# A change to a kernel

A Trainium2 kernel in raw Bass. Each change is traced through the code before it is run; then its result is given, and at the end why.

## The inputs

From the reference program:

~~~python
D_MODEL = 2048
BATCH = 1
SEQ = 256
DEPTH = 1
GRID_W = 64
CTX_LEN = 256
EPS = 1e-6
A_WIDTH = D_MODEL // 2
A_HEAD = 64
A_HEADS = A_WIDTH // A_HEAD
A_DECAY_RANK = 64
A_ICLR_RANK = 64
A_LN_EPS = 64e-5
B_WIDTH = D_MODEL // 2
B_HEADS = 4
B_KEY = B_WIDTH // 2
B_DK = B_KEY // B_HEADS
B_DV = B_WIDTH // B_HEADS
B_GATE_RANK = 16
B_GATE_NORM = 16.0
B_CHUNK = 64
IN_SIZES = (3 * A_WIDTH, A_WIDTH, 2 * A_DECAY_RANK, 2 * A_ICLR_RANK,
            B_KEY, B_KEY, B_WIDTH, B_WIDTH, 2 * B_GATE_RANK, D_MODEL, D_MODEL)
P_IN = 3 * A_WIDTH + A_WIDTH + 2 * A_DECAY_RANK + 2 * A_ICLR_RANK + 2 * B_KEY + 2 * B_WIDTH + 2 * B_GATE_RANK + 2 * D_MODEL
_first_inputs = first_inputs
_narrow_inputs = first_inputs
DEPTH_2 = 2
HEAD_DIM = 128
ROPE_THETA = 10000.0
NORM_EPS = 1e-6
A_HEADS_2 = 8
A_WIDTH_2 = A_HEADS_2 * HEAD_DIM
DIL_CONFIGS = ((128, 1), (512, 4), (2048, 16))
B_VDIM = 2 * HEAD_DIM
B_WIDTH_2 = B_HEADS * B_VDIM
Q_BLOCK = 128
C_HEADS = D_MODEL // HEAD_DIM
def setup_inputs(seed=0):
    out = dict(first_inputs(seed))
    for name, value in second_inputs(seed + 1).items():
        if name != "x":
            out[name + "_2"] = value
    return out
def setup_inputs(seed=0):
    import zlib
    import numpy as np
    out = dict(_drawn_inputs(seed))
    spreads = {}
    factors = {'norm_ab_2': 4.393, 'subln_ab_2': 8.0, 'norm_c_2': 8.0, 'final_norm_2': 2.84}
    for name, (base, spread) in spreads.items():
        noise = np.random.default_rng([zlib.crc32(name.encode()), seed]).standard_normal(out[name].shape)
        drawn = base * np.exp(spread * noise) if base else spread * noise
        out[name] = __import__('jax').numpy.asarray(drawn.astype(out[name].dtype))
    for name, factor in factors.items():
        out[name] = (out[name] * factor).astype(out[name].dtype)
    return out
~~~

## The kernel

This version passes the check below. Parts that the changes do not touch are left out, as marked.

~~~python
import itertools
import math
from contextlib import ExitStack
import concourse.bass as bass
from concourse import mybir
F32 = mybir.dt.float32
F32R = mybir.dt.float32r
ALU = mybir.AluOpType
ACT = mybir.ActivationFunctionType
AX = mybir.AxisListType
P = 128
T = 256
KT = 16
UK = 8
RING = 4
LEAD = 3
# ... lines 17 to 20 left out
PAIRS = 8
# ... lines 22 to 25 left out
U_LORA, U_PAIR, U_GLA, U_MERGE, U_OUT, U_HEAD, U_DIFF = 6, 8, 12, 6, 2, 8, 16
S_LORA = 0
S_PAIR = S_LORA + U_LORA
S_GLA = S_PAIR + U_PAIR * PAIRS
# ... lines 30 to 56 left out
def build(nc, stream, xT, par, pair_par, gk_w, consts, consts2, outT):
    ctx = ExitStack()
    with ctx:
# ... lines 60 to 63 left out
        raw = [sb(f"raw{r}", UK * P).ap().rearrange("p (k n) -> p k n", k=UK) for r in range(RING)]
        whi = [sb(f"whi{r}", UK * P, F32R).ap().rearrange("p (k n) -> p k n", k=UK) for r in range(RING)]
        wlo = [sb(f"wlo{r}", UK * P, F32R).ap().rearrange("p (k n) -> p k n", k=UK) for r in range(RING)]
# ... lines 67 to 106 left out
        hi_done = sem("hi_done")
        lo_done = sem("lo_done")
        unit_used = sem("unit_used")
        def load_unit(sp, slot, unit):
            sp.dma_start(raw[slot].rearrange("p k n -> p (k n)"), stream[bass.ds(unit, 1)].rearrange("a p n -> (a p) n")
                         if not isinstance(unit, int) else stream[unit]).then_inc(raw_in[slot], 16)
        def split_hi(act, slot, s):
# ... lines 114 to 120 left out
            if not isinstance(s, int) or s >= RING:
                act.wait_ge(unit_used, s - (RING - 1))
            nc.scalar.activation(whi[slot], raw[slot], ACT.Copy).then_inc(hi_done, 1)
        def split_lo(pool, slot, s):
            if not isinstance(s, int):
                i, per, k = s
                s = i * per + k
            pool.wait_ge(hi_done, s + 1)
            if not isinstance(s, int) or s >= RING:
                pool.wait_ge(unit_used, s - (RING - 1))
            nc.gpsimd.tensor_tensor(wlo[slot], raw[slot], whi[slot].bitcast(F32), ALU.subtract).then_inc(lo_done, 1)
        def mm_unit(pe, slot, s, out, sel, k0, first, last):
            pe.wait_ge(lo_done, s + 1)
            ins = None
            for k in range(UK):
                mh, ml = ahi[:, sel, k0 + k, :], alo[:, sel, k0 + k, :]
                nc.tensor.matmul(out, whi[slot][:, k, :], mh, start=first and k == 0, stop=False)
                nc.tensor.matmul(out, whi[slot][:, k, :], ml, start=False, stop=False)
                ins = nc.tensor.matmul(out, wlo[slot][:, k, :], mh, start=False, stop=last and k == UK - 1)
            return ins.then_inc(unit_used, 1)
# ... lines 141 to 147 left out
        def mm_wide(pe, slot, s, bank, hl, k0, first, last, tile_ready=None):
            pe.wait_ge(lo_done, s + 1)
            both_parts = ps[:, bank, :].rearrange("p (b t) -> p b t", b=2)
            ins = None
            for k in range(UK):
                if tile_ready is not None:
                    tile_ready(k0 + k)
                nc.tensor.matmul(both_parts, whi[slot][:, k, :], hl[:, :, k0 + k, :], start=first and k == 0, stop=False)
                ins = nc.tensor.matmul(ps[:, bank, 0:T], wlo[slot][:, k, :], hl[:, 0, k0 + k, :], start=False,
                                       stop=last and k == UK - 1)
            return ins.then_inc(unit_used, 1)
# ... lines 159 to 210 left out
        def sp_mod(sp):
            with sp.Fori(1, U_MOD // DEEP) as i:
# ... lines 213 to 216 left out
        def sp_stream(sp):
            for s in range(U_LORA):
                if s >= RING:
                    sp.wait_ge(lo_done, s - RING + 1)
                load_unit(sp, s % RING, U_MOD + s)
        def sp_loop(sp, base, n):
            with sp.Fori(0, n // RING) as i:
                for r in range(RING):
                    sp.wait_ge(lo_done, i * RING + (base + r - RING + 1))
# ... lines 226 to 231 left out
        def dve_cond(dve):
# ... lines 233 to 241 left out
            nc.vector.tensor_tensor(chl[:, :, 2:4], scond, chl[:, :, 0:2].bitcast(F32), ALU.subtract).then_inc(s_clo, 1)
# ... lines 243 to 254 left out
        def pe_mod(pe):
            pe.wait_ge(s_clo, 1)
            pe.wait_ge(s_sel, 1)
            for m in range(U_MOD):
# ... lines 259 to 264 left out
                else:
                    n = SPLIT.index(m)
                    pe.wait_ge(mod_lo, n + 1)
                    for b in range(2):
                        nc.tensor.matmul(ps[0:4, QBANK[q] + b, :], chl[:, k, :], whi[n % RING][:, 4 * b:4 * b + 4, :],
                                         start=k == 0, stop=False, skip_group_check=True)
                    for b in range(2):
                        ins = nc.tensor.matmul(ps[0:2, QBANK[q] + b, :], chl[:, k, 0:2], wlo[n % RING][:, 4 * b:4 * b + 4, :],
# ... lines 273 to 310 left out
        def dve_hl(dve, k):
            for s in range(2):
                dve.wait_ge(s_xn, 2 * k + s + 1)
                dve.wait_ge(s_hhi, 2 * k + s + 1)
                nc.vector.scalar_tensor_tensor(alo[:, s, k, :], xin[:, s, k, :], mod_v[:, k, s:s + 1],
                                               ahi[:, s, k, :].bitcast(F32), ALU.add, ALU.subtract).then_inc(s_hlo, 1)
        def act_mod(act):
            for m in range(U_MOD):
                if m not in PLAIN:
# ... lines 320 to 323 left out
                    nc.scalar.activation(whi[n % RING].rearrange("p k n -> p (k n)"), mraw[m % DEEP], ACT.Copy)\
# ... lines 325 to 351 left out
        def dve_mod(dve):
            def lora_lo(s):
                dve.wait_ge(hi_done, s + 1)
                nc.vector.tensor_tensor(wlo[s], raw[s], whi[s].bitcast(F32), ALU.subtract).then_inc(lo_done, 1)
            for m in range(U_MOD):
                if m not in PLAIN:
# ... lines 358 to 361 left out
                    nc.vector.tensor_tensor(wlo[n % RING].rearrange("p k n -> p (k n)"), mraw[m % DEEP],
                                            whi[n % RING].rearrange("p k n -> p (k n)").bitcast(F32), ALU.subtract)\
# ... lines 364 to 385 left out
        def pool_mod(pool):
            pool.wait_ge(lo_done, 3)
            split_lo(pool, 3, 3)
        s_lcp = sem("s_lcp")
        def pe_lora(pe):
            def step(kt, t, slot, k):
                out = ps[:, 2 + t, :]
                nc.tensor.matmul(out, whi[slot][:, k, :], ahi[:, :, kt, :], start=kt == 0, stop=False)
                nc.tensor.matmul(out, whi[slot][:, k, :], alo[:, :, kt, :], start=False, stop=False)
                return nc.tensor.matmul(out, wlo[slot][:, k, :], ahi[:, :, kt, :], start=False, stop=kt == KT - 1)
            pe.wait_ge(lo_done, 3)
            for k in range(UK):
                pe.wait_ge(s_hlo, 2 * k + 2)
                for t in range(3):
                    ins = step(k, t, t, k)
                    if k == UK - 1:
                        ins.then_inc(unit_used, 1)
                if k == 0:
                    pe_turn(pe, 3)
            for t in range(3):
                pe.wait_ge(lo_done, 4 + t)
# ... lines 407 to 409 left out
                ins.then_inc(unit_used, 1)
        def act_lora(act):
            for s in range(RING, U_LORA + LEAD):
                split_hi(act, s % RING, s)
            act.wait_ge(unit_used, 6)
# ... lines 415 to 417 left out
        def pool_lora(pool):
            for s in range(RING, U_LORA + LEAD):
                split_lo(pool, s % RING, s)
# ... lines 421 to 477 left out
        def pair_unit(j, n):
            return S_PAIR + j * U_PAIR + n
        def sp_pairs(sp):
            for i in range(PAIRS):
                if i < 2:
                    sp.dma_start(params[i], pair_par[i]).then_inc(R["pst_in"].sem, 16)
                for n in range(U_PAIR):
                    s = pair_unit(i, n)
                    sp.wait_ge(lo_done, s - RING + 1)
# ... lines 487 to 505 left out
        def pieces(pe, s, out, sel, k0, per):
            pe.wait_ge(lo_done, s + 1)
            for k in range(UK):
                mh, ml = ahi[:, sel, k0 + k, :], alo[:, sel, k0 + k, :]
                nc.tensor.matmul(out, whi[s % RING][:, k, :], mh, start=k0 + k == 0, stop=False)
                nc.tensor.matmul(out, whi[s % RING][:, k, :], ml, start=False, stop=False)
                ins = nc.tensor.matmul(out, wlo[s % RING][:, k, :], mh, start=False, stop=k0 + k == KT - 1)
                if k == UK - 1:
                    ins.then_inc(unit_used, 1)
                if (k + 1) % per == 0:
                    yield
        def proj(pe, j):
            def tile(n, out, sel, per):
                for u in range(2):
                    yield from pieces(pe, pair_unit(j, n + u), out, sel, UK * u, per)
# ... lines 521 to 558 left out
        def pe_inverse(pe, i, feed):
# ... lines 560 to 644 left out
            for lv in range(1, LEVELS + 1):
                for d in range(2):
                    if lv == 1:
                        R["ev_x"].wait(pe, i * 2 + d + 1)
                    else:
                        R["x_up"].wait(pe, i * 8 + (lv - 2) * 2 + d + 1)
                    apart(pe)
                    for h, a, e, b in cells():
                        m, x = MB[side(b), d, cell(h, a, e)], X[side(b), cell_x(d, h, a, e)]
                        if lv < LEVELS:
                            o = (h * 2 + a) * H
                            ins = nc.tensor.matmul(ps[side(e), 2 + 2 * d + b, o:o + H], m, halved(x, lv, d), start=True, stop=True)
# ... lines 657 to 660 left out
                    if lv > 1 or d:
                        R["xt_ev"].wait(pe, i * 10 + (lv - 1) * 2 + d)
# ... lines 663 to 667 left out
                    beside(2 * (lv - 1) + d)
                    if lv == 1 and d and i:
                        R["dsq"].wait(pe, i)
                        nc.tensor.matmul(ps[:, 0, T:], headw, ytmp, start=True, stop=True).then_inc(R["var_mm"].sem, 1)
                for d in range(2):
                    R["xt_ev"].wait(pe, i * 10 + (lv - 1) * 2 + d + 1)
                    R["y_ev"].wait(pe, i * 10 + (lv - 1) * 2 + d + 1)
                    apart(pe)
                    for h, a, b, e in cells():
                        x = XT[side(e), d, cell(h, a, b)]
                        if lv < LEVELS:
                            y = ((b * 2 + h) * 2 + a) * H
                            ins = nc.tensor.matmul(spaced(ps[side(b), 2 + 2 * d + e, :], lv)[:, :, h * 2 + a, :], x,
                                                   YY[side(e), d, y:y + H].rearrange("p (q m) -> p q m", m=1 << lv),
                                                   start=True, stop=True)
                        else:
                            o = ((h * 2 + a) * 2 + b) * H
                            ins = nc.tensor.matmul(ps[side(e), 2 + 2 * d, o:o + H], YY[side(e), d, cell(h, a, b)],
                                                   halved(x, lv, 1 - d).squeeze(1), start=True, stop=True)
                    ins.then_inc(R["x_mm" if lv < LEVELS else "xtf_mm"].sem, 1)
# ... lines 688 to 789 left out
        def act_hi(act, j, n):
            s = pair_unit(j, n)
# ... lines 792 to 804 left out
        def act_pad_k(act, j):
            act.wait_ge(unit_used, pair_unit(j, 2))
# ... lines 807 to 810 left out
        def act_pad_r(act, j):
            act.wait_ge(unit_used, pair_unit(j, 4))
# ... lines 813 to 815 left out
        def act_pad_v(act, j):
            act.wait_ge(unit_used, pair_unit(j, 6))
# ... lines 818 to 849 left out
        def act_inverse(act, i):
            def turned(lv, d):
                R["t_mm"].wait(act, i * 10 + (lv - 1) * 2 + d + 1)
# ... lines 853 to 855 left out
            act.wait_ge(unit_used, pair_unit(i, 8))
# ... lines 857 to 893 left out
                nc.scalar.activation(tok2[:, 512 * d:512 * d + 512], ps[:, 7, :], ACT.Copy).then_inc(R["kt_ok"].sem, 1)
            act_hi(act, i + 1, 4)
            R["zc"].wait(act, i + 1)
            nc.scalar.activation(zs, zt, ACT.Tanh, scale=0.5).then_inc(R["tz"].sem, 1)
            turned(5, 0)
            R["vt_mm"].wait(act, i + 1)
            nc.scalar.activation(VT, ps[:, 7, :].rearrange("p (c f) -> p c f", c=4), ACT.Copy).then_inc(R["vt_ok"].sem, 1)
            turned(5, 1)
        def act_scan(act, i):
            j = i + 1
            def rhs(q):
                R["rhs_mm"].wait(act, i * 8 + q + 1)
                nc.scalar.activation(RR.rearrange("p (h v) -> p h v", h=2), ps[:, 2:4, 0:C], ACT.Copy)\
                    .then_inc(R["rhs_ev"].sem, 1)
            def solved(q):
                R["u_mm"].wait(act, i * 8 + q + 1)
                nc.scalar.activation(UU.rearrange("p (h v) -> p h v", h=2), ps[:, 2:4, C:2 * C], ACT.Copy)\
                    .then_inc(R["u_ev"].sem, 1)
            if j == PAIRS:
                for q in range(8):
                    rhs(q)
                    solved(q)
                    if q % 2 == 0:
                        act_hi(act, j, 5 + q // 2)
                return
            rhs(0)
            act_pad_k(act, j)
            solved(0)
            act_tanh_w(act, j)
            rhs(1)
            act_hi(act, j, 5)
            solved(1)
            act_tanh_a(act, j)
            rhs(2)
            act_pad_r(act, j)
            act_ksq(act, j)
            solved(2)
            act_hi(act, j, 6)
            rhs(3)
            act_norm_ln(act, j)
            solved(3)
            act_norm_exp(act, j)
            act_exp_neg(act, j)
            rhs(4)
            act_exp(act, j)
            solved(4)
            act_hi(act, j, 7)
            rhs(5)
            act_hi(act, j + 1, 0)
            solved(5)
            rhs(6)
            act_pad_v(act, j)
            solved(6)
            act_hi(act, j + 1, 1)
            rhs(7)
            act_hi(act, j + 1, 2)
            solved(7)
        def act_pairs(act):
            R["pad_zero"].wait(act, 3)
            R["kconst"].wait(act, 3)
            act_hi(act, 0, 3)
            act_tanh_w(act, 0)
            act_hi(act, 0, 4)
            act_tanh_a(act, 0)
            act_hi(act, 0, 5)
            act_exp_neg(act, 0)
            act_exp(act, 0)
            act_pad_k(act, 0)
            act_hi(act, 0, 6)
            act_hi(act, 0, 7)
            act_pad_r(act, 0)
            act_ksq(act, 0)
            act_norm_ln(act, 0)
            act_norm_exp(act, 0)
            act_hi(act, 1, 0)
            act_pad_v(act, 0)
            for i in range(PAIRS):
                act_inverse(act, i)
                act_scan(act, i)
        def pool_pairs(pool):
# ... lines 974 to 982 stand in the diff
            return mask.unsqueeze(1).broadcast_to([P, 8, C])
        def conv(dve, j, pad, ctx_pad, out, done, ready, weights):
            R[ready[0]].wait(dve, ready[1])
            n = 9 if ctx_pad is None else 12
            ox = out[:, 0:T].rearrange("p (y x) -> p y x", y=4)
            for k in range(9):
                win = pad[:, k // 3:k // 3 + 4, k % 3:k % 3 + 64]
                w = weights[:, k:k + 1]
                if k == 0:
                    nc.vector.tensor_scalar(ox, win, w, None, ALU.mult).then_inc(R[done].sem, 1)
                else:
                    R[done].wait(dve, j * n + (k if ctx_pad is None else k + max(0, min(k - 1, 3))))
                    nc.vector.scalar_tensor_tensor(ox, win, w, ox, ALU.mult, ALU.add).then_inc(R[done].sem, 1)
                yield
                if ctx_pad is not None and 1 <= k <= 3:
                    win = ctx_pad[:, k - 1:k + 255]
                    w = weights[:, 2 + k:3 + k]
                    oc = out[:, T:]
                    if k == 1:
                        nc.vector.tensor_scalar(oc, win, w, None, ALU.mult).then_inc(R[done].sem, 1)
                    else:
                        R[done].wait(dve, j * n + 2 * k)
                        nc.vector.scalar_tensor_tensor(oc, win, w, oc, ALU.mult, ALU.add).then_inc(R[done].sem, 1)
                    yield
        def dve_half(dve, j):
            pp = params[j % 2]
            R["pst_in"].wait(dve, j * 16 + 16)
            if j:
                R["ta_ok"].wait(dve, j * 2)
            nc.vector.tensor_scalar(hpar[:, 0:4], pp[:, PP["w0"]:PP["w0"] + 4], 0.5, None, ALU.mult).then_inc(R["hp"].sem, 1)
            nc.vector.tensor_scalar(hpar[:, 4:5], pp[:, PP["k_a"]:PP["k_a"] + 1], 0.5, None, ALU.mult)\
                .then_inc(R["hp"].sem, 1)
            R["hp"].wait(dve, j * 3 + 2)
            nc.vector.tensor_scalar(hpar[:, 5:6], hpar[:, 4:5], -1.0, 1.0, ALU.mult, ALU.add).then_inc(R["hp"].sem, 1)
        def dve_decay(dve, j):
            TW = turns[j % 2]
            R["tw_ok"].wait(dve, j * 2 + 2)
            nc.vector.tensor_scalar(TW, TW, -DECAY / 2, -DECAY / 2, ALU.mult, ALU.add).then_inc(R["logw"].sem, 1)
            R["logw"].wait(dve, j + 1)
            nc.vector.tensor_tensor_scan(CW[:, 0, :], keep, TW[:, 0, :], 0.0, ALU.mult, ALU.add).then_inc(R["cw"].sem, 1)
            nc.vector.tensor_tensor_scan(CW[:, 1, ::-1], keep, TW[:, 1, ::-1], 0.0, ALU.mult, ALU.add)\
                .then_inc(R["cw"].sem, 1)
        def dve_conv_k(dve, j):
            yield from conv(dve, j, padk, padc, kc, "conv_k", ("pad_k", j * 2 + 2), params[j % 2][:, PP["k"]:PP["k"] + 9])
        def dve_conv_r(dve, j):
            yield from conv(dve, j, padr, None, rc, "conv_r", ("pad_r", j + 1), params[j % 2][:, PP["r"]:PP["r"] + 9])
        def dve_conv_v(dve, j):
            if j:
                R["vt_mm"].wait(dve, j)
            yield from conv(dve, j, padk, padc, vc, "conv_v", ("pad_v", j * 2 + 2), params[j % 2][:, PP["v"]:PP["v"] + 9])
        def dve_keys(dve, j):
            pp = params[j % 2]
            R["conv_k"].wait(dve, j * 12 + 12)
            nc.vector.tensor_scalar(kkn, kc, pp[:, PP["k_k"]:PP["k_k"] + 1], None, ALU.mult).then_inc(R["kk"].sem, 1)
        def dve_norm_k(dve, j):
            R["rsn"].wait(dve, j + 1)
            R["kk"].wait(dve, j + 1)
            nc.vector.tensor_tensor(kkn, kkn, halves[j % 2], ALU.mult).then_inc(R["kkn_ok"].sem, 1)
        def dve_beta(dve, j):
            R["kkn_ok"].wait(dve, j + 1)
            R["ta_ok"].wait(dve, j * 2 + 2)
            if j:
                R["bt_mm"].wait(dve, 2 * j)
            nc.vector.scalar_tensor_tensor(BE, TA, 1.0, kkn.unsqueeze(1).broadcast_to([P, 2, 512]), ALU.add, ALU.mult)\
                .then_inc(R["be1"].sem, 1)
        def dve_kd(dve, j):
            R["hp"].wait(dve, j * 3 + 3)
            R["be1"].wait(dve, j + 1)
            nc.vector.tensor_scalar(TA, TA, hpar[:, 4:5], hpar[:, 5:6], ALU.mult, ALU.add).then_inc(R["kd"].sem, 1)
        def dve_keyed(dve, j):
            R["exps"].wait(dve, j * 2 + 1)
            R["be1"].wait(dve, j + 1)
            nc.vector.scalar_tensor_tensor(BE, BE, 0.5, KA, ALU.mult, ALU.mult).then_inc(R["be_ok"].sem, 1)
        def dve_keyed_ways(dve, j):
            R["kd"].wait(dve, j + 1)
            nc.vector.tensor_tensor(TA, TA, kc.unsqueeze(1).broadcast_to([P, 2, 512]), ALU.mult).then_inc(R["kd2"].sem, 1)
        def dve_scaled_keys(dve, j):
            R["kd2"].wait(dve, j + 1)
            R["be_ok"].wait(dve, j + 1)
            nc.vector.tensor_tensor(KA, KA, TA, ALU.mult).then_inc(R["ka_ok"].sem, 1)
# ... lines 1063 to 1065 left out
            R["exps"].wait(dve, j * 2 + 2)
            R["kkn_ok"].wait(dve, j + 1)
            for d in range(2):
                at, before = (slice(1, C), slice(0, C - 1)) if d == 0 else (slice(0, C - 1), slice(1, C))
                nc.vector.scalar_tensor_tensor(eight(AL[:, d, :])[:, :, at], eight(CW[:, d, :])[:, :, before], -1.0,
                                               k8[:, :, at], ALU.mult, ALU.mult).then_inc(R["ar_ok"].sem, 1)
                edge = slice(0, 1) if d == 0 else slice(C - 1, C)
                nc.vector.tensor_scalar(eight(AL[:, d, :])[:, :, edge], k8[:, :, edge], -1.0, None, ALU.mult)\
                    .then_inc(R["ar_ok"].sem, 1)
        def dve_rho(dve, j):
            DECS = decays[j % 2]
            R["conv_r"].wait(dve, j * 9 + 9)
            nc.vector.tensor_tensor(halves[j % 2].rearrange("p (d t) -> p d t", d=2), CW[:, :, 0:T],
                                    rc.unsqueeze(1).broadcast_to([P, 2, T]), ALU.mult).then_inc(R["rho_ok"].sem, 1)
            ends = eight(CW[:, 0, :])[:, :, C - 1]
            nc.vector.tensor_copy(DECS[:, 0:4, 0], ends[:, 4:8]).then_inc(R["dec_ok"].sem, 1)
            nc.vector.tensor_copy(DECS[:, 4:8, 0], ends[:, 0:4]).then_inc(R["dec_ok"].sem, 1)
            nc.vector.tensor_copy(DECS[:, :, 1], eight(CW[:, 1, :])[:, ::-1, 0]).then_inc(R["dec_ok"].sem, 1)
        def dve_bonus_in(dve, j):
            R["kd2"].wait(dve, j + 1)
            if j:
                R["bonus_mm"].wait(dve, j)
            nc.vector.tensor_tensor(bon, TA[:, 0, 0:T], TA[:, 1, 0:T], ALU.add).then_inc(R["bon1"].sem, 1)
            R["bon1"].wait(dve, j + 1)
            R["conv_r"].wait(dve, j * 9 + 9)
            nc.vector.scalar_tensor_tensor(bon, bon, params[j % 2][:, PP["r_k"]:PP["r_k"] + 1], rc, ALU.mult, ALU.mult)\
                .then_inc(R["bon_ok"].sem, 1)
        def dve_ysum(dve, i):
            R["ys1"].wait(dve, i + 1)
            nc.vector.tensor_tensor(ysum, ps[:, 7, 0:T], ysum, ALU.add).then_inc(R["ys_ok"].sem, 1)
        def dve_ydev(dve, i, bank=0):
            R["mean_mm"].wait(dve, i + 1)
            nc.vector.scalar_tensor_tensor(ydev, ps[:, bank, 0:T], -1.0 / C, ysum, ALU.mult, ALU.add)\
                .then_inc(R["dev_ok"].sem, 1)
        def dve_gated(dve, i):
            pp = params[i % 2]
            R["rsv"].wait(dve, i + 1)
            R["dev_ok"].wait(dve, i + 1)
            nc.vector.scalar_tensor_tensor(ydev, ydev, pp[:, PP["ln_g"]:PP["ln_g"] + 1], yrs, ALU.mult, ALU.mult)\
                .then_inc(R["y1"].sem, 1)
            R["y1"].wait(dve, i + 1)
            R["bonp_ok"].wait(dve, i + 1)
            nc.vector.scalar_tensor_tensor(ydev, ydev, pp[:, PP["ln_b"]:PP["ln_b"] + 1], bonp, ALU.add, ALU.add)\
                .then_inc(R["y2"].sem, 1)
            R["y2"].wait(dve, i + 1)
            R["z_ok"].wait(dve, i + 1)
            nc.vector.scalar_tensor_tensor(YA[:, i, :], ydev, 0.5, zs, ALU.mult, ALU.mult).then_inc(R["pair_done"].sem, 1)
        def go(gen, n):
            for _ in range(n):
                next(gen, None)
        def dve_inverse(dve, i, conv_v):
            X = turns[1 - i % 2].rearrange("p d t -> p (d t)")
            X_heads = X.rearrange("p (h a d t) -> p h d a t", h=2, a=2, d=2)
            X_ways = X.rearrange("p (c d t) -> p d c t", d=2, c=4)
            def one_head(h):
                return slice(2 * h * P, 2 * h * P + 2 * P)
            def masked(out, bank, h, mask, signal):
                nc.vector.tensor_tensor(out[:, :, one_head(h)].rearrange("p d (c t) -> p d c t", c=4),
                                        ps[:, bank, :].rearrange("p (d c t) -> p d c t", d=2, c=4),
                                        mask.unsqueeze(2).broadcast_to([P, 2, 4, C]), ALU.mult).then_inc(R[signal].sem, 1)
            def queried(h):
                R["prod_q"].wait(dve, i * 2 + h + 1)
                nc.vector.tensor_tensor(BKR[:, 512 * h:512 * h + 512].rearrange("p (d x t) -> p d x t", d=2, x=4),
                                        ps[:, 7, :].rearrange("p (d x t) -> p d x t", d=2, x=4),
                                        incl.unsqueeze(2).broadcast_to([P, 2, 4, C]), ALU.mult)\
                    .then_inc(R["ev_q"].sem, 1)
            if i:
                dve_ysum(dve, i - 1)
            R["prod_b"].wait(dve, i + 1)
            masked(MB, 2, 0, strict, "ev_mb")
            masked(MB, 3, 1, strict, "ev_mb")
            R["prod_a"].wait(dve, i + 1)
            for h in range(2):
                nc.vector.tensor_tensor(X_heads[:, h], ps[:, 4 + h, :].rearrange("p (d a t) -> p d a t", d=2, a=2),
                                        one.unsqueeze(2).broadcast_to([P, 2, 2, P]), ALU.mult).then_inc(R["ev_x1"].sem, 1)
            R["ev_x1"].wait(dve, i * 2 + 2)
            for d in range(2):
                x = X_ways[:, d].rearrange("p c (e t) -> p c e t", e=2)
                nc.vector.tensor_tensor(x, x, eye.unsqueeze(1).unsqueeze(1).broadcast_to([P, 4, 2, C]), ALU.add)\
                    .then_inc(R["ev_x"].sem, 1)
# ... lines 1146 to 1151 stand in the diff
            for lv in range(1, LEVELS + 1):
                for d in range(2):
                    R["y_mm"].wait(dve, i * 10 + (lv - 1) * 2 + d + 1)
                    if lv < LEVELS:
                        nc.vector.tensor_tensor(YY[:, d, 0:T].rearrange("p (b c t) -> p b c t", b=2, c=4),
                                                ps[:, 2 + 2 * d:4 + 2 * d, 0:P].rearrange("p b (c t) -> p b c t", c=4),
                                                merge[:, lv - 1, d].unsqueeze(1).unsqueeze(1).broadcast_to([P, 2, 4, H]),
                                                ALU.mult).then_inc(R["y_ev"].sem, 1)
                    else:
                        nc.vector.tensor_tensor(YY[:, d, :].rearrange("p (c b t) -> p b c t", c=4, b=2),
                                                ps[:, 2 + 2 * d:4 + 2 * d, 0:T].rearrange("p b (c t) -> p b c t", c=4),
                                                last[:, d].unsqueeze(1).unsqueeze(1).broadcast_to([P, 2, 4, C]), ALU.mult)\
                            .then_inc(R["y_ev"].sem, 1)
                    if lv == 1 and d == 0:
                        R["prod_k"].wait(dve, i * 2 + 1)
                        masked(MK, 7, 0, strict, "ev_mk")
                    elif lv == 2 and d == 0:
# ... lines 1169 to 1174 stand in the diff
                    R["tz"].wait(dve, i + 1)
                    nc.vector.scalar_tensor_tensor(zs, zs, 1.0, zt, ALU.add, ALU.mult).then_inc(R["z_ok"].sem, 1)
                for d in range(2):
                    if lv < LEVELS:
                        R["x_mm"].wait(dve, i * 8 + (lv - 1) * 2 + d + 1)
                        x = X_ways[:, d].rearrange("p c (q two m) -> p c q two m", two=2, m=1 << lv)[:, :, :, d, :]
                        up = spaced(ps[:, 2 + 2 * d:4 + 2 * d, :].rearrange("p e t -> p (e t)"), lv)[:, :, 0:4, :]
                        nc.vector.tensor_tensor(x, up.rearrange("p q c m -> p c q m"), x, ALU.add).then_inc(R["x_up"].sem, 1)
                    else:
                        R["xtf_mm"].wait(dve, i * 2 + d + 1)
                        xt = halved(XT[:, d, :], lv, 1 - d)
                        nc.vector.tensor_tensor(xt, ps[:, 2 + 2 * d, 0:T].rearrange("p (c t) -> p c t", t=H), xt,
                                                ALU.add).then_inc(R["xtf"].sem, 1)
                if lv == 1:
                    R["prod_k"].wait(dve, i * 2 + 2)
                    masked(MK, 7, 1, strict, "ev_mk")
                    go(conv_v, 1)
                elif lv == 2:
                    queried(1)
                    go(conv_v, 2)
                elif lv == 3:
                    if i:
                        dve_gated(dve, i - 1)
                    go(conv_v, 2)
                elif lv == 4:
                    if i + 1 < PAIRS:
# ... lines 1201 to 1206 stand in the diff
                conv_k, conv_r, conv_v = dve_conv_k(dve, j), dve_conv_r(dve, j), dve_conv_v(dve, j)
            def state(q):
                R["s_mm"].wait(dve, i * 7 + q + 1)
                nc.vector.tensor_tensor(ST[:, (q + 1) % 2], ps[:, 4:6, 0:C],
                                        decays[i % 2][:, q, :].unsqueeze(2).broadcast_to([P, 2, C]), ALU.mult)\
                    .then_inc(R["st_ok"].sem, 1)
            R["dec_ok"].wait(dve, i * 3 + 3)
            if j == PAIRS:
                for q in range(7):
                    state(q)
                return None
            go(conv_k, 5)
            state(0)
            go(conv_k, 7)
# ... lines 1221 to 1227 stand in the diff
            dve_norm_k(dve, j)
            dve_beta(dve, j)
            dve_kd(dve, j)
# ... lines 1231 to 1252 stand in the diff
            dve_keyed(dve, 0)
            dve_kd(dve, 0)
            dve_keyed_ways(dve, 0)
            dve_scaled_keys(dve, 0)
            dve_bonus_in(dve, 0)
            conv_v = dve_conv_v(dve, 0)
            for i in range(PAIRS):
                dve_inverse(dve, i, conv_v)
                if i == PAIRS - 1:
                    dve_gate_weights(dve, 0)
                conv_v = dve_scan(dve, i)
        place[0] = 2048
        YB = area(KT // 2 * T).rearrange("p (k t) -> p k t", t=T)
        VF = area(1024)
        GL = area(1024).rearrange(dd, d=2)
        GE = area(1024).rearrange(dd, d=2)
        GC = area(1024).rearrange(dd, d=2)
        QD = area(512).rearrange(dd, d=2)
        KI = area(512).rearrange(dd, d=2)
        KS = area(1024).rearrange(dd, d=2)
        VTG = area(1024).rearrange("p (c f) -> p c f", c=4)
        KST = area(1024).rearrange("p (d c f) -> p d c f", d=2, c=4)
        AT = area(512).rearrange("p (d c t) -> p d c t", d=2, c=2)
        SG = area(1024).rearrange("p (b d v) -> p b d v", b=2, d=2)
        zg = area(512)
        sqg = area(512)
        rsg = area(256)
        DEC = area(16).rearrange("p (d c) -> p d c", d=2)
        gkw_all, gkw, gbias = kck, pad0[:, 0:256], pad0[:, 256:260]
        gmask = cns[:, CN["gmask"]].rearrange("p (d t) -> p d t", d=2)
        names = ("gw_in=16 gw_ok:2 gk_mm:2 vf_ok:2 gabs:2 gexp:1 gln:1 gl1:2 gl2:1 gc:2 dif:2 eq:1 ekn:1 eks:1 dec:2 "
                 "qd_ok:1 ki_ok:1 ks_ok:1 att_mm:1 at_ok:2 vt_mm:1 vt_ok:1 kst_mm:1 kst_ok:1 ds_mm:7 "
                 "st_ok:14 o_step:3 o_mm:1 tz:2 z_ok:2 sq:1 ms_mm:1 lns:1 rs:1 y1:2 head_done:1 const=6")
        free.extend(((mod_used, U_MOD), (mod_hi, len(SPLIT)), (mod_lo, len(SPLIT)), (s_sq, KT), (s_sqmm, KT), (s_xn, 2 * KT),
                     (s_hhi, 2 * KT), (s_hlo, 2 * KT), (s_turn, 4), (s_rowa, 4), (s_rowb, 4), (s_mod, 4), (s_gm, 2), (s_par, 32),
                     (s_x, 16), (s_silu, 1), (s_cond, 2), (s_chi, 1), (s_clo, 1), (s_sel, 1), (s_ms, 1), (s_root, 1),
                     (s_rstd, 1), (s_lcp, 3)))
        free.extend((handle, U_MOD // DEEP * 16) for handle in mraw_in)
        retire(R)
        G = counts("g", names, GH)
        y16 = W[:, 0:KT * T].rearrange("p (k t) -> p k t", k=KT)
        Y_PARTS = (slice(0, 4), slice(4, 8), slice(8, 12), slice(12, 14), slice(14, 16))
        def q_held(i):
            return ps[:, 4, T:] if i else ps[:, 0, 0:T]
        def z_held(i, n):
            return ps[:, 0, T:] if i == 0 and n == 0 else ps[:, 4, T * n:T * n + T]
        def y_high(act, n):
            k = Y_PARTS[n]
            nc.scalar.activation(ahi[:, 1, k, :], y16[:, k, :], ACT.Copy).then_inc(M["yhi"].sem, 1)
        def y_low(dve, n):
            k = Y_PARTS[n]
            M["yhi"].wait(dve, n + 1)
            nc.vector.tensor_tensor(alo[:, 1, k, :], y16[:, k, :], ahi[:, 1, k, :].bitcast(F32), ALU.subtract)\
                .then_inc(M["ylo"].sem, 1)
        def pe_gates(pe, i):
            G["gw_ok"].wait(pe, 2 * i + 2)
            for d in range(2):
                nc.tensor.matmul(ps[:, 5 + d, :], gkw[0:32, P * d:P * d + P], LG[:, :], start=True, stop=True)\
                    .then_inc(G["gk_mm"].sem, 1)
        def pe_gla_first(pe, feed):
            def fill(n):
                for _ in range(n):
                    next(feed)
            fill(4)
            R["ys1"].wait(pe, PAIRS)
            pe_gates(pe, 0)
            R["ys_ok"].wait(pe, PAIRS)
            nc.tensor.matmul(ps[:, 3, 0:T], headw, ysum, start=True, stop=True).then_inc(R["mean_mm"].sem, 1)
            fill(4)
            R["dsq"].wait(pe, PAIRS)
            nc.tensor.matmul(ps[:, 3, T:], headw, ytmp, start=True, stop=True).then_inc(R["var_mm"].sem, 1)
            for _ in feed:
                pass
            R["lnv"].wait(pe, PAIRS)
        def pe_gla(pe, feed):
            for i in range(GH):
                def tile(k, out, sel):
                    mm_tile(pe, S_GLA, i, U_GLA, k, out, sel)
                def next_v(u):
                    s = S_GLA + (i + 1) * U_GLA + u
# ... lines 1333 to 1413 left out
        def act_gla(act):
            for i in range(GH):
# ... lines 1416 to 1419 left out
                def values(n):
                    act.wait_ge(unit_used, S_GLA + i * U_GLA + (2, 10)[n])
# ... lines 1422 to 1464 left out
                act.wait_ge(unit_used, S_GLA + i * U_GLA + 12)
# ... lines 1466 to 1486 left out
        def pool_gla(pool):
            with pool.Fori(0, GH) as i:
                for k in range(U_GLA):
                    split_lo(pool, (S_GLA + k + LEAD) % RING, (i, U_GLA, S_GLA + k + LEAD))
# ... lines 1491 to 1500 left out
        def dve_gla(dve):
# ... lines 1502 to 1506 left out
            for i in range(GH):
# ... lines 1508 to 1514 left out
                nc.vector.tensor_tensor(GL, GL, GE, ALU.subtract).then_inc(G["gl2"].sem, 1)
# ... lines 1516 to 1521 left out
                for d in range(2):
                    g3 = GC[:, d, :].rearrange("p (c t) -> p c t", t=C)
                    e = C - 1 if d == 0 else 0
                    nc.vector.tensor_tensor(KS[:, d, :].rearrange("p (c t) -> p c t", t=C),
                                            g3[:, :, e:e + 1].broadcast_to([P, 8, C]), g3, ALU.subtract)\
# ... lines 1527 to 1530 left out
                dve.wait_ge(unit_used, i * U_GLA + (S_GLA + 4))
# ... lines 1532 to 1534 left out
                dve.wait_ge(unit_used, i * U_GLA + (S_GLA + 8))
# ... lines 1536 to 1584 left out
        def act_ysplit(act):
            split_hi(act, (S_MERGE + LEAD) % RING, S_MERGE + LEAD)
# ... lines 1587 to 1589 left out
            split_hi(act, (S_MERGE + 1 + LEAD) % RING, S_MERGE + 1 + LEAD)
# ... lines 1591 to 1610 left out
        def pe_merge(pe):
            G["z_ok"].wait(pe, 2 * GH)
            G["st_ok"].wait(pe, GH * 14)
            with pe.Fori(0, KT // 2) as i:
# ... lines 1615 to 1630 left out
        def act_merge(act):
            with act.Fori(0, KT // 2) as i:
                def hi(*ks):
                    for k in ks:
                        split_hi(act, (S_MERGE + k + LEAD) % RING, (i, 12, S_MERGE + k + LEAD))
                for n in range(2):
                    k = U_MERGE * n
                    bank = 4 - 4 * n
                    act.wait_ge(unit_used, i * 12 + (S_MERGE + k + 2))
# ... lines 1640 to 1642 left out
                    act.wait_ge(unit_used, i * 12 + (S_MERGE + k + 4))
# ... lines 1644 to 1651 left out
        def pool_stream(pool, base, n):
            with pool.Fori(0, n // RING) as i:
                for k in range(RING):
                    split_lo(pool, (base + k + LEAD) % RING, (i, RING, base + k + LEAD))
        def sp_merge(sp):
            with sp.Fori(0, KT // 2) as i:
                for r in range(2 * U_MERGE):
                    sp.wait_ge(lo_done, i * (2 * U_MERGE) + (S_MERGE + r - RING + 1))
# ... lines 1660 to 1675 left out
        def dve_merge(dve):
            with dve.Fori(0, KT // 2) as i:
                for n in range(2):
# ... lines 1679 to 1690 left out
                    dve.wait_ge(unit_used, i * 12 + (S_MERGE + U_MERGE * n + 6))
# ... lines 1692 to 1702 left out
                    nc.vector.tensor_tensor(mlo[:, nsl, :].rearrange("p a t -> p (a t)"), mx[:, n, :],
                                            mhi[:, nsl, :].rearrange("p a t -> p (a t)").bitcast(F32), ALU.subtract)\
# ... lines 1705 to 1711 left out
        def out_phase(name, base, gate, hl, ready, gain, width, split, act_then):
# ... lines 1713 to 1716 left out
            def pe_(pe):
# ... lines 1718 to 1729 left out
                with pe.Fori(1, KT // 4) as j:
                    body(j * 2)
                    body(j * 2 + 1)
            def act_(act):
                def hi(i, k):
                    split_hi(act, (base + k + LEAD) % RING, (i, RING, base + k + LEAD))
# ... lines 1736 to 1756 left out
                last = S_END - LEAD - base
# ... lines 1758 to 1768 left out
            def pool_(pool):
                if base == S_OUT3:
                    pool_stream(pool, base, U_OUT * KT - RING)
                    for s in range(S_END - RING + LEAD, S_END):
                        split_lo(pool, s % RING, s)
                else:
                    pool_stream(pool, base, U_OUT * KT)
            def dve_(dve):
                nc.vector.memset(ps[:, 7, 0:width], 0.0).then_inc(N["acc"].sem, 1)
                def pair(i, last=False):
                    for n in range(2):
                        dve.wait_ge(unit_used, i * RING + (base + n + 3))
# ... lines 1781 to 1793 left out
                        if split:
                            done.wait(dve, i * 2 + n + 1)
                            N["hhi"].wait(dve, i * 2 + n + 1)
                            nc.vector.scalar_tensor_tensor(alo[:, 0, gsl, :].rearrange("p a t -> p (a t)"), x, gain[:, gsl],
                                                           ahi[:, 0, gsl, :].rearrange("p a t -> p (a t)").bitcast(F32),
                                                           ALU.mult, ALU.subtract).then_inc(N["hlo"].sem, 1)
# ... lines 1800 to 1808 left out
                with dve.Fori(0, KT // 2 - 1) as i:
# ... lines 1810 to 1891 left out
        def dve_lam(dve):
            L["lex"].wait(dve, 1)
            nc.vector.tensor_tensor(lamv[:, 4:5], lamv[:, 3:4], lamv[:, 2:3], ALU.subtract).then_inc(L["d"].sem, 1)
# ... lines 1895 to 1929 left out
        def head_phase(name, base, heads, maskname, y0, out, ready, scale, pe_between, residual):
# ... lines 1931 to 1933 left out
            def pe_(pe):
# ... lines 1935 to 1969 left out
                with pe.Fori(0, heads - 1) as i:
                    body(i, True)
                body(heads - 1, False)
            def act_(act):
                with act.Fori(0, heads) as i:
                    def hi(*ks):
                        for k in ks:
                            split_hi(act, (base + k + LEAD) % RING, (i, U_HEAD, base + k + LEAD))
                    for b in range(2):
                        act.wait_ge(unit_used, i * U_HEAD + (base + 2 * b + 2))
# ... lines 1980 to 1988 left out
                    act.wait_ge(unit_used, i * U_HEAD + (base + 6))
# ... lines 1990 to 1996 left out
                    act.wait_ge(unit_used, i * U_HEAD + (base + 8))
# ... lines 1998 to 2009 left out
            def dve_(dve):
                def body(i, first=False):
# ... lines 2012 to 2050 left out
                    dve.wait_ge(unit_used, i * U_HEAD + (base + 8))
# ... lines 2052 to 2064 left out
                    nc.vector.tensor_tensor(alo[:, 1, nsl, :].rearrange("p a t -> p (a t)"), yv,
                                            ahi[:, 1, nsl, :].rearrange("p a t -> p (a t)").bitcast(F32), ALU.subtract)\
                        .then_inc(A["done"].sem, 1)
                body(0, True)
                with dve.Fori(1, heads) as i:
# ... lines 2070 to 2081 left out
        def diff_phase(name, base, heads, y0, scale):
# ... lines 2083 to 2089 left out
            def pe_(pe):
# ... lines 2091 to 2141 left out
                with pe.Fori(0, heads - 1) as i:
                    body(i, True)
                body(heads - 1, False)
            def act_(act):
                with act.Fori(0, heads) as i:
                    def hi(*ks):
                        for k in ks:
                            split_hi(act, (base + k + LEAD) % RING, (i, U_DIFF, base + k + LEAD))
                    def turned(n):
                        act.wait_ge(unit_used, i * U_DIFF + (base + 2 * n + 2))
# ... lines 2152 to 2157 left out
                    def copied(held, n):
                        act.wait_ge(unit_used, i * U_DIFF + (base + 2 * n + 2))
# ... lines 2160 to 2205 left out
            def dve_(dve):
                with dve.Fori(0, heads) as i:
# ... lines 2208 to 2270 left out
                    nc.vector.tensor_tensor(alo[:, 1, nsl, :].rearrange("p a t -> p (a t)"), yv2,
                                            ahi[:, 1, nsl, :].rearrange("p a t -> p (a t)").bitcast(F32), ALU.subtract)\
# ... lines 2273 to 2483 left out
~~~

## The check

Each version is built for the chip and then run in the instruction-level simulator with its race detector on. The run must end, and the outputs must be finite and agree with the reference within bounds. A version can fail by a data race, a semaphore race, a deadlock, NaN or inf, wrong values, a read of memory that it has not written, or a refusal by the build. The simulator fills memory that was never written with NaN and refuses most reads of bytes that still belong to an earlier tile.

## Change 1, to the kernel above

~~~diff
--- before.py
+++ after.py
@@ -974,9 +974,11 @@
             nc.gpsimd.memset(padk, 0.0).then_inc(R["pad_zero"].sem, 1)
             nc.gpsimd.memset(padr, 0.0).then_inc(R["pad_zero"].sem, 1)
             nc.gpsimd.memset(padc, 0.0).then_inc(R["pad_zero"].sem, 1)
-            with pool.Fori(0, PAIRS) as i:
-                for k in range(U_PAIR):
-                    split_lo(pool, (S_PAIR + k + LEAD) % RING, (i, U_PAIR, S_PAIR + k + LEAD))
+        def dve_lo(dve, j, n):
+            s = pair_unit(j, n)
+            dve.wait_ge(hi_done, s + 1)
+            dve.wait_ge(unit_used, s - (RING - 1))
+            nc.vector.tensor_tensor(wlo[s % RING], raw[s % RING], whi[s % RING].bitcast(F32), ALU.subtract).then_inc(lo_done, 1)
         def eight(v):
             return v.rearrange("p (c t) -> p c t", c=8)
         def bc8(mask):
@@ -1146,6 +1148,8 @@
             if i:
                 dve_ydev(dve, i - 1)
             else:
+                dve_lo(dve, 1, 1)
+                dve_lo(dve, 1, 2)
                 dve_rho(dve, 0)
                 R["rho_ok"].wait(dve, 1)
                 R["dec_ok"].wait(dve, 3)
@@ -1169,6 +1173,8 @@
                         queried(0)
                     elif lv == 3:
                         go(conv_v, 2)
+                if lv == 2 and i + 1 < PAIRS:
+                    dve_lo(dve, i + 1, 3)
                 if lv == 4:
                     go(conv_v, 3)
                 elif lv == LEVELS:
@@ -1201,6 +1207,8 @@
                         dve_half(dve, i + 1)
             R["bonus_mm"].wait(dve, i + 1)
             nc.vector.tensor_tensor(bonp, ps[:, 0, 0:T], vc[:, 0:T], ALU.mult).then_inc(R["bonp_ok"].sem, 1)
+            if i + 1 < PAIRS:
+                dve_lo(dve, i + 1, 4)
         def dve_scan(dve, i):
             j = i + 1
             if j < PAIRS:
@@ -1221,7 +1229,9 @@
             dve_keys(dve, j)
             state(1)
             dve_decay(dve, j)
+            dve_lo(dve, j, 5)
             state(2)
+            dve_lo(dve, j, 6)
             go(conv_r, 7)
             state(3)
             go(conv_r, 2)
@@ -1231,22 +1241,32 @@
             state(4)
             dve_keyed(dve, j)
             dve_keyed_ways(dve, j)
+            dve_lo(dve, j, 7)
             state(5)
             dve_alpha(dve, j)
             dve_scaled_keys(dve, j)
+            dve_lo(dve, j + 1, 0)
             state(6)
             dve_rho(dve, j)
             dve_bonus_in(dve, j)
+            dve_lo(dve, j + 1, 1)
+            dve_lo(dve, j + 1, 2)
             return conv_v
         def dve_pairs(dve):
             nc.vector.memset(kst_[:, 0:1], 1e-12).then_inc(R["kconst"].sem, 1)
             nc.vector.memset(kst_[:, 1:2], LN_EPS).then_inc(R["kconst"].sem, 1)
             nc.vector.memset(kst_[:, 2:3], 1.0).then_inc(R["kconst"].sem, 1)
             dve_half(dve, 0)
+            dve_lo(dve, 0, 3)
+            dve_lo(dve, 0, 4)
+            dve_lo(dve, 0, 5)
             dve_decay(dve, 0)
+            dve_lo(dve, 0, 6)
             go(dve_conv_k(dve, 0), 13)
             dve_keys(dve, 0)
+            dve_lo(dve, 0, 7)
             go(dve_conv_r(dve, 0), 10)
+            dve_lo(dve, 1, 0)
             dve_norm_k(dve, 0)
             dve_alpha(dve, 0)
             dve_beta(dve, 0)
~~~

### Trace

1. Hunks in order.
- `pool_pairs`: the `Fori` of `split_lo` goes; `dve_lo(dve, j, n)` appears. It touches `raw`, `whi`, `wlo`, `hi_done`, `unit_used`, `lo_done`.
- `dve_inverse`, `i == 0`: `dve_lo` for (1,1) and (1,2) before `dve_rho(dve, 0)`.
- `dve_inverse`, `lv == 2`: (i+1,3), after the first `d` loop, before the `x_mm` loop.
- `dve_inverse` end: (i+1,4).
- `dve_scan`: (j,5) before `state(2)`, (j,6) after it, (j,7) before `state(5)`, (j+1,0) before `state(6)`, (j+1,1) and (j+1,2) at the end.
- `dve_pairs`: (0,3), (0,4), (0,5) before `dve_decay`; (0,6) after it; (0,7) after `dve_keys`; (1,0) after `conv_r`.

2. Are the same units covered, once each? `S_PAIR = 6` and the removed loop ran s = 6+3 = 9 through 6+56+7+3 = 72. The new sequence: `dve_pairs` gives 9..14; inverse 0 gives 15, 16, 17, 18; scan 0 (j=1) gives 19, 20, 21, 22, 23, 24; inverse 1 gives 25, 26; and so on. Scan 6 (j=7) gives (7,5)=67 through (8,2)=72. Inverse 7 fails `i + 1 < PAIRS`; scan 7 returns before any `dve_lo`. The total is 64 units in ascending order, and the `lv == 2` line stands outside the `d` loop, so it runs once.

3. Is the instruction legal? It is fp32 minus fp32 bits of an F32R buffer into F32R, all in SBUF. `lora_lo` issues the same form on DVE. All three operands are whole 128-partition buffers, so both inputs start in one quadrant and the hang described in the Trainium skill's VectorE page is not armed by the instruction itself. No PSUM is touched.

4. Buffer hazards. The write of `wlo[s % RING]` must follow PE's read for unit s-4: `unit_used >= s-3` covers units 0..s-4. The read of `whi`/`raw` follows `hi_done >= s+1`. SP reloads `raw` only at `lo_done >= s-RING+1`, so unit s+4 waits for s+1. PE waits `lo_done >= s+1`, and the `whi` rewrite for s+4 follows PE's use of s. Each edge survives if `lo_done` counts in unit order.

5. First handover of `lo_done`: Pool splits 4..8 in `pool_lora`, then DVE splits 9. Can DVE's increment for 9 overtake Pool's for 8? DVE's own `unit_used >= 6` proves only units 0..5, so it does not order 6, 7, 8. The other wait, `hi_done >= 10`, is met by ACT's `act_hi(act, 0, 3)`, which stands after `R["pad_zero"].wait(act, 3)`. Those three increments are Pool memsets queued behind the split of unit 8. The Trainium skill's GPSIMD page says a core starts the next instruction only after its share of the last, and that completion needs all eight cores; a finished memset therefore implies that unit 8's split has finished on every core. Chain: Pool 8, `pad_zero`, ACT hi 9, DVE lo 9. Ordered.

6. Second handover: DVE ends at 72, Pool starts with 73 in `pool_gla`. Pool now gets there early and waits `hi_done >= 74` and `unit_used >= 70`. By PE's own `lo_done` wait for unit 69, the latter proves lo only through 69. SP's load of 73 waits `lo_done >= 70`, no more. ACT's hi of 73 is (8,3), which belongs inside `act_inverse(7)`, whose lines 857 to 893 are left out. If it follows any `turned`, then `t_mm` of inverse 7 needs `ev_x` of inverse 7 from DVE, issued behind lo 72 at the end of scan 6, and DVE is strict FIFO. That orders it. The unit after it, (8,4), visibly stands late, between the `kt_ok` copy and `turned(5, 0)`. The exact place of (8,3) is not shown, so this edge stays probable rather than closed.

7. Prologue deadlock test, DVE against ACT. ACT order: hi 9, tanh_w, hi 10, tanh_a, hi 11, exp_neg, exp, pad_k, hi 12, hi 13, pad_r, ksq, norm_ln, norm_exp, hi 14, pad_v. DVE: half, lo 9, 10, 11, decay, lo 12, conv_k, keys, lo 13, conv_r, lo 14, norm_k. hi 11 precedes exp_neg, so DVE reaches decay before ACT needs `cw`. hi 12 follows exp and pad_k, which need decay and earlier units; decay is ahead of lo 12. conv_k needs `pad_k`, which precedes hi 12. hi 13 precedes ksq, which needs `kk` from `dve_keys`, ahead of lo 13. conv_r needs `pad_r`, behind hi 13 only. hi 14 follows norm_exp, which needs ksq; DVE's `keys` is already issued. norm_k follows lo 14, and `rsn` is already before hi 14 on ACT. No cycle on printed lines.

8. PE's side in the prologue: lo 12 needs `unit_used >= 9`, so unit 8 used, whose lo is Pool's. lo 13 needs unit 9, lo 14 needs unit 10; both are split earlier by DVE. Supply always precedes demand.

9. Inverse 0: lo 15 and 16 need hi 15 and 16 and `unit_used >= 13`. `act_inverse` waits `unit_used` for `pair_unit(0, 8)` = 14 at its top, and unit 13's lo was issued in the prologue. The hi calls for 15 and 16 are in omitted lines. A cycle would need ACT to reach them only after `rho_ok`. Question open, unsupported by anything printed.

10. Scan, middle trip i=3, j=4. (4,5) before `state(2)`: ACT's hi follows `rhs(1)`, which needs at most `state(0)`, already done; tanh_w is ahead, and `dve_decay` waits for that too. (4,6) after `state(2)`: hi follows `solved(2)`; ksq before it needs `kk`, issued before `state(1)`. pad_r needs units (4,2), (4,3), split at the end of scan 2 and in inverse 3. (4,7): hi follows `solved(4)` and is ahead of `rhs(5)`; exp_neg and exp need `cw`, long issued. Its use wait needs units through (4,3). (5,0): hi precedes `solved(5)`, ahead of `state(5)`. (5,1), (5,2): hi stand around `rhs(7)`, which needs `state(6)`, already issued; use through (4,6) needs its lo, issued after `state(2)`. All close.

11. Inverse, (i+1,4) at the end: hi precedes `turned(5, 0)`, and DVE has by then passed `xtf_mm`, beyond `turned(5, ...)`. Closed. (i+1,3) stalls DVE at lv 2 before `x_up`. It deadlocks only if ACT's hi comes after `turned(3, 0)`. That line is left out; its successor at level 4/5 suggests an earlier place, and PE's need for the unit comes no sooner than the k tile's two units (i+1,0) and (i+1,1), split in scan i-1 for i >= 1.

12. The last trip: scan 7 has no `dve_lo`; ACT's hi of (8,5) onwards is served by `pool_gla`, whose first instruction is the wait for hi 73. Scan 6 leaves 70, 71, 72 split before inverse 7, so PE's early GLA units are supplied.

13. Weighing. Coverage, buffer edges, the first handover and every printed scan position close. The riskiest access is the shared `lo_done` at 8 to 9, closed by `R["pad_zero"].wait(act, 3)` ahead of `act_hi(act, 0, 3)`. What remains is the hidden ACT place of (i+1,3) and of (1,1), (1,2): a hang first, or a semaphore race at 72 to 73. Neither follows from a printed line, so the forecast is a pass with that reserve.

Verdict before the run: it passes the check (chance of passing: 70 in 100).

### Result

The version failed with a semaphore race.

~~~text
SemaphoreRace: Pool (I-732) increments semaphore 106:lo_done from 73 to 74 and is not ordered after SP (I-21043)'s wait for it >= 72, which can be met by DVE (I-5715) (incremented it to 72) and also by this update: on hardware the wait may pass after either.
~~~

## Trying a fix

Pool's increment of `lo_done` from 73 to 74 is the split of unit 73, its first in `pool_gla`. SP's wait for 72 counts DVE's increments up to unit 71. The removed `Fori` kept units 9 to 73 on one queue; now DVE ends at 72 and Pool takes over. `split_lo` for 73 waits only for `unit_used` >= 70, which proves units through 69, and for `hi_done` >= 74. ACT's split of 73 likely stands before anything that needs DVE's 71 and 72, so step 6's condition fails. Pool must follow DVE's last split. A wait for `S_GLA + LEAD` = 6 + 64 + 3 = 73 at the end of `pool_pairs` supplies that once, before the loop. The handover from 8 to 9 is already ordered through `pad_zero`.

~~~diff
--- before.py
+++ after.py
@@ -975,4 +975,5 @@
             nc.gpsimd.memset(padr, 0.0).then_inc(R["pad_zero"].sem, 1)
             nc.gpsimd.memset(padc, 0.0).then_inc(R["pad_zero"].sem, 1)
+            pool.wait_ge(lo_done, S_GLA + LEAD)
         def dve_lo(dve, j, n):
             s = pair_unit(j, n)
~~~

Only DVE can bring `lo_done` to 73, and every Pool increment from 74 on now follows the counted ones, so waits of SP and PE up to 73 are safe. DVE reaches that count at the end of scan 6 without a split from Pool beyond unit 8, so no cycle shows. The risk left is a race or wrong count in a later phase that the stopped run did not reach. Chance of passing: 87 in 100.

The patched version passed the check.

The pass confirms the missing order at the handover to Pool, though the patched version was not run on a chip. The wait cures the fault: no increment of Pool's from unit 73 on can stand in for one of DVE's. It gives up only an early split of unit 73 beside DVE's last ones and keeps every `dve_lo`. The head of `pool_gla`, before its `Fori`, would serve too. Where ACT splits 73 was a guess at left-out lines.

## Why change 1 failed

For a wait for at least a count, an uncounted increment is safe when ordered after the wait, or after the increments that the wait counted. Before the change, Pool's own queue order gave the second for units 71 to 73.

If Pool ran early, SP could reload `raw[3]` under DVE's unit 71 (not run). Whether a chip can reach that depends on ACT's unprinted split of unit 73: unclear.

The trace in hindsight. Step 6 reached the right handover and found that, by PE's own `lo_done` wait, `unit_used >= 70` "proves lo only through 69", but left the edge "probable rather than closed", and step 13 forecast a pass. It leaned on an order through ACT whose place is not printed, and it stopped SP at unit 73. Two loads further, unit 75 waits for 72, which neither of Pool's own waits puts before its increment to 74.

The printed code also shows what such a handover carries: `lora_lo` lets DVE make the first three increments, and `pool_mod` opens with `pool.wait_ge(lo_done, 3)` before `split_lo(pool, 3, 3)`. The change has no such wait at 73.

Step 4 set the right condition, "if `lo_done` counts in unit order"; step 6 did not establish it. Step 13 nevertheless counted the buffer edges as closed and named the handover at 8 to 9 as the riskiest while 72 to 73 was open. It kept a reserve for a race there but set it aside because it did not follow "from a printed line"; the order has to be shown, and no printed line showed it. Step 5's chain through `pad_zero` held: the patched version passed with no wait added there.

To carry over. When a change moves part of a counting semaphore's increments to another engine, check at each handover that the new engine's first increment is ordered after the old engine's last one, by a wait on that count or another proven order, or else after every wait that does not count it. Follow the waiting engine past the handover until its waits count the new engine's increments.
